# A change to a kernel

A Trainium2 kernel in raw Bass. Each change is traced through the code before it is run; then its result is given, and at the end why.

## The inputs

From the reference program:

~~~python
D_MODEL = 1024
BATCH = 1
SEQ = 256
DEPTH = 1
PLE_DIM = 256
D_POOL = 512
POOL_WINDOWS = (2, 4, 8, 16)
N_POOL_GROUPS = len(POOL_WINDOWS)
POOL_GROUP = D_POOL // N_POOL_GROUPS
D_ATTN = D_MODEL - D_POOL
N_HEADS = 8
HEAD_DIM = D_ATTN // N_HEADS
MOBA_BLOCK = 256
MOBA_TOPK = 3
Q_CHUNK = 32
NUM_BUCKETS = 32
MAX_DISTANCE = 128
D_FF = 2816
CONV_WIDTH = 3
EPS = 1e-6
D_IN = D_POOL + 3 * D_ATTN
DEPTH_2 = 2
N_MEM = 256
N_MIXERS = 3
HEAD_DIM_2 = 64
MIX_HEADS = 12
MIX_WIDTH = MIX_HEADS * HEAD_DIM_2
XA_HEADS = 4
XA_WIDTH = XA_HEADS * HEAD_DIM_2
OUT_IN = MIX_WIDTH + XA_WIDTH
ROPE_THETA = 500000.0
ROT_DIM = HEAD_DIM_2 // 4
LN_EPS = 1e-5
RMS_EPS = 1e-6
DEEPNORM_ALPHA = (2.0 * DEPTH_2) ** 0.25
DEEPNORM_BETA = (8.0 * DEPTH_2) ** -0.25
NSA_KV_HEADS = 4
NSA_GROUP = MIX_HEADS // NSA_KV_HEADS
NSA_KV_WIDTH = NSA_KV_HEADS * HEAD_DIM_2
CMP_LEN = 32
CMP_STRIDE = 16
CMP_HIDDEN = 128
SEL_BLOCK = 64
SEL_TOPK = 16
WINDOW = 512
NSA_QBLOCK = 32
MLA_Q_RANK = 256
def setup_inputs(seed=0):
    out = dict(first_inputs(seed))
    for name, value in second_inputs(seed + 1).items():
        if name != "x":
            out[name + "_2"] = value
    return out
def setup_inputs(seed=0):
    import zlib
    import numpy as np
    out = dict(_drawn_inputs(seed))
    spreads = {}
    factors = {'conv_b': 3.584,
     'nsa_cmp_pe_2': 6.227,
     'mla_q_norm_2': 8.0,
     'mla_kv_norm_2': 8.0,
     'moe_b_grp_2': 6.314,
     'moe_b_exp_2': 8.0}
    for name, (base, spread) in spreads.items():
        noise = np.random.default_rng([zlib.crc32(name.encode()), seed]).standard_normal(out[name].shape)
        drawn = base * np.exp(spread * noise) if base else spread * noise
        out[name] = __import__('jax').numpy.asarray(drawn.astype(out[name].dtype))
    for name, factor in factors.items():
        out[name] = (out[name] * factor).astype(out[name].dtype)
    return out
~~~

## The kernel

This version passes the check below. Parts that the changes do not touch are left out, as marked.

~~~python
from contextlib import ExitStack
import numpy as np
import concourse.bass as bass
from concourse import mybir
F32 = mybir.dt.float32
F32R = mybir.dt.float32r
I32 = mybir.dt.int32
ALU = mybir.AluOpType
ACT = mybir.ActivationFunctionType
AX = mybir.AxisListType
T, D = 256, 1024
KC = 8
BIG = 1.0e30
DFF = 2816
NJ = DFF // 128
ALPHA = 4.0 ** 0.25
CAP = 64
NCMP = 15
TWO_PI_INV = float(np.float32(1.0 / (2.0 * np.pi)))
MAGIC = float(1.5 * 2.0 ** 23)
def two_pi_parts():
    parts, rest = [], 2.0 * np.pi
    for _ in range(4):
        m, e = np.frexp(rest)
        p = np.ldexp(np.floor(m * 512.0) / 512.0, e)
        parts.append(float(p))
        rest -= p
    return parts
# ... lines 29 to 61 left out
C_ID, C_MASK, C_COK, C_INV, C_CNT, C_RANK, C_FLIP, C_UP, C_ONE, C_IOTA = 0, 128, 384, 414, 438, 502, 506, 634, 762, 890
C_TWO = C_IOTA + CAP
C_ALL = C_TWO + CAP
class Queue:
    def __init__(self, sem, serial=False):
        self.sem, self.count, self.ops, self.seen = sem, 0, [], {}
        self.serial = serial
    def wait(self, *toks):
        for tok in toks:
            if tok is None:
                continue
            if isinstance(tok, list):
                self.wait(*tok)
                continue
            sem, n = tok
            if self.seen.get(sem.name, 0) < n:
                self.seen[sem.name] = n
                self.ops.append(("wait", sem, n))
    def do(self, fn, *toks, inc=True):
        self.wait(*toks)
        if self.serial and self.count:
            self.wait((self.sem, self.count))
        if not inc:
            self.ops.append(("op", fn, None, 0))
            return None
        self.count += 1
        self.ops.append(("op", fn, self.sem, 1))
        return (self.sem, self.count)
    def dma(self, fn, sem, *toks):
        self.wait(*toks)
        self.ops.append(("op", fn, sem, 16))
# ... lines 93 to 111 left out
    def __init__(self, ap):
        self.ap, self.free = ap, []
        Place.made.append(self)
class Slot:
    def __init__(self, ap, sems):
        self.ap, self.halves = ap, [Place(ap[:, 0:2048]), Place(ap[:, 2048:4096])]
        for h, s in zip(self.halves, sems):
            h.sem, h.n = s, 0
    def give(self, toks):
        for h in self.halves:
            h.free = list(toks)
    free = property(None, give)
class Ring:
    def __init__(self, places):
        self.places, self.at = places, 0
    def take(self):
        p = self.places[self.at % len(self.places)]
        self.at += 1
        return p
def build(nc, ins, out, const, onehot, scratch):
    ctx = ExitStack()
    Place.made.clear()
    with ctx:
        def sb(name, shape, dt=F32):
            return ctx.enter_context(nc.sbuf_tensor(name, shape, dt))
        def sem(name):
            return ctx.enter_context(nc.semaphore(name))
        PE, V, S, G, SP = (Queue(sem(n)) for n in ("s_pe", "s_dve", "s_act", "s_pool", "s_sp"))
        G.serial = V.serial = S.serial = True
        banks = [Place(ctx.enter_context(nc.psum_tensor(f"ps{i}", [128, 512], F32))) for i in range(8)]
        work = Ring(banks[0:4])
        acc = banks[4:8]
        NSLOT = 5
        slots = []
        for i in range(NSLOT):
            if i == NSLOT - 2:
                with ExitStack() as same:
                    cuts = Ring([Place([same.enter_context(nc.sbuf_tensor(f"{n}{j}", [128, 1024], F32R))
                                        for n in ("phi", "plo")]) for j in range(4)])
            slots.append(Slot(sb(f"w{i}", [128, 4096]), (sem(f"s_wa{i}"), sem(f"s_wb{i}"))))
        wring, mring = Ring(slots[:NSLOT - 2]), Ring(slots)
        ahead = []
        def fetch(units):
            got = [stream(*u, halves=h) for u, h in units]
            ahead.extend(got)
        def fork(count, tok, short, long):
            queues = (PE, V, S, G, SP)
# ... lines 159 to 163 left out
            free = [list(p.free) for p in Place.made]
            n0, pre = [h.n for p in slots for h in p.halves], list(ahead)
            ends = []
            for path in (short, long):
# ... lines 168 to 171 left out
                for p, f in zip(Place.made, free):
                    p.free = list(f)
                for h, n in zip([h for p in slots for h in p.halves], n0):
                    h.n = n
                ahead[:] = pre
                path()
                ends.append(([(q.count, q.seen, q.ops) for q in queues], [h.n for p in slots for h in p.halves],
                             wring.at, mring.at, list(ahead)))
            assert ends[0][1:] == ends[1][1:]
            join = []
# ... lines 182 to 195 left out
        def stream(*parts, halves=False):
            if ahead:
                return ahead.pop(0)
            sl = (mring if halves else wring).take()
            toks = []
            for h, (dst, src) in zip(sl.halves, parts):
                SP.dma(lambda e, d=dst(sl.ap), s=src: e.dma_start(d, s), h.sem,
                       h.free if halves else [o.free for o in sl.halves])
                h.n += 16
                toks.append((h.sem, h.n))
            sl.free = []
            return sl, toks
        def cols(w, kc, n0, n):
            return (lambda a: a[:, 0:kc * n].rearrange("p (c n) -> p c n", c=kc),
                    w[:, n0:n0 + n].rearrange("(c p) n -> p c n", p=128))
        def wview(sl, kc, n):
            return sl.ap[:, 0:kc * n].rearrange("p (c n) -> p c n", c=kc)
        x = sb("x", [128, 2, D])
        with ExitStack() as same:
            hTr, yTr = (same.enter_context(nc.sbuf_tensor(n, [128, KC, T], F32R)) for n in ("hTr", "yTr"))
# ... lines 216 to 223 left out
        with ExitStack() as same:
            xgr = [same.enter_context(nc.sbuf_tensor(f"xgr{i}", [128, 2048], F32R)) for i in range(2)]
            whr = [same.enter_context(nc.sbuf_tensor(f"whr{i}", [128, 2, 512], F32R)) for i in range(4)]
            wlr = [same.enter_context(nc.sbuf_tensor(f"wlr{i}", [128, 2, 512], F32R)) for i in range(4)]
        with ExitStack() as same:
            h2h, h2l = (same.enter_context(nc.sbuf_tensor(n, [128, NJ, T], F32R)) for n in ("h2h", "h2l"))
# ... lines 230 to 243 left out
        def sm(n):
            a = small[:, sm_at[0]:sm_at[0] + n]
            sm_at[0] += n
            return a
        ar_at = [0]
        def ar(n):
            a = arena[:, ar_at[0]:ar_at[0] + n]
            ar_at[0] += n
            assert ar_at[0] <= 12360
            return a
        G_MIX, G_FFN, PSC, QN, KN, CW, CB = 0, 8, 16, 20, 22, 23, 89
# ... lines 255 to 283 left out
        NROWS = at
# ... lines 285 to 311 left out
        def gain(i, row, after=None):
            g = gains[i]
            G.dma(lambda e, a=g.ap, r=row: e.dma_start(a[:, :], r.partition_broadcast(128)), g.sem, g.free, after)
            g.n += 16
            g.free = []
            return g, (g.sem, g.n)
        half_pow = sm(8)
        k_pow = G.do(lambda e: e.memset(half_pow, -0.5))
        def rsqrt(dst, src, eps, scale, tok):
            a = V.do(lambda e: e.tensor_scalar(dst, src, scale, eps, ALU.mult, ALU.add), tok)
            n = src.shape[-1]
            return G.do(lambda e: e.tensor_tensor(dst, dst, half_pow[:, 0:n], ALU.pow), a, k_pow)
        sq = sm(8)
        rstd = sm(4)
        mean = sm(4)
        flip = [0]
        def evac(dst, src, tok, scale=None, eng=None):
            if eng is None:
                flip[0] ^= 1
                eng = "S" if flip[0] else "V"
            if eng == "S":
                if scale is None:
                    return S.do(lambda e: e.copy(dst, src), tok)
                return S.do(lambda e: e.mul(dst, src, scale), tok)
            if scale is None:
                return V.do(lambda e: e.tensor_copy(dst, src), tok)
            return V.do(lambda e: e.tensor_scalar(dst, src, scale, None, ALU.mult), tok)
        def evac2(dst, src, tok, scale=None):
            hi, lo = dst
            if scale is None:
                a = S.do(lambda e: e.copy(hi, src), tok)
                return V.do(lambda e: e.tensor_tensor(lo, src, hi.bitcast(F32), ALU.subtract), a)
            a = S.do(lambda e: e.mul(hi, src, scale), tok)
            return V.do(lambda e: e.scalar_tensor_tensor(lo, src, scale, hi.bitcast(F32), ALU.mult, ALU.subtract), a)
        plan, cutq = [], []
        def split():
            if not plan:
                return
            u = plan[0]
            if u["at"] == 0:
                u["sl"], u["wt"] = stream(*u["parts"])
            j, m, sl, pc = u["at"], u["m"], u["sl"], cuts.take()
            hi, lo = (a[:, 0:m] for a in pc.ap)
            src = sl.ap[:, j * m:j * m + m]
            a = S.do(lambda e: e.copy(hi, src), u["wt"], pc.free)
            k = V.do(lambda e: e.tensor_tensor(lo, src, hi.bitcast(F32), ALU.subtract), a, u["wt"])
            u["at"] += 1
            if u["at"] == u["n"]:
                sl.free = [k]
                plan.pop(0)
            cutq.append((pc, k))
        def start(units):
            plan.extend(dict(parts=p, m=m, n=n, at=0) for p, m, n in units)
            for _ in range(4):
                split()
        def by_cols(w, n0, n):
            return [cols(w, KC, n0, n)], 2 * n, KC // 2
        def three(out, l, r, first, last, group=False, inc=False):
            for i, (a, b) in enumerate(((0, 0), (0, 1), (1, 0))):
                d = PE.do(lambda e, a=a, b=b, i=i: e.matmul(out, l[a], r[b], start=first and i == 0, stop=last and i == 2,
                                                            skip_group_check=group), inc=inc and i == 2)
            return d
        def tok3(pair, ltok, n, use):
            bks = [work.take() for _ in range(2)]
            PE.wait(ltok, *[b.free for b in bks])
            for j in range(KC // 2):
                pc, k = cutq.pop(0)
                PE.wait(k)
                ds = []
                for t in range(2):
                    for q in range(2):
                        d = three(bks[t].ap[:, 0:n], [a[:, 2 * j + q, t * 128:t * 128 + 128] for a in pair],
                                  [a[:, q * n:q * n + n] for a in pc.ap], j == 0 and q == 0, j == 3 and q == 1, inc=q == 1)
                    ds.append(d)
                pc.free = [d]
                split()
            for t in range(2):
                bks[t].free = [use(t, bks[t].ap, ds[t])]
            return d
        def feat3(pair, ltok, n, chunk, use):
            bks = [work.take() for _ in range(2)]
            PE.wait(ltok, *[b.free for b in bks])
            for j in range(KC // 2):
                pc, k = cutq.pop(0)
                PE.wait(k)
                ds = []
                for c in range(2):
                    for h in range(2):
                        for q in range(2):
                            o = q * n + chunk(c, h)
                            d = three(bks[c].ap[:, h * 256:h * 256 + 256], [a[:, o:o + 128] for a in pc.ap],
                                      [a[:, 2 * j + q, :] for a in pair], j == 0 and q == 0 and h == 0,
                                      j == 3 and q == 1 and h == 1, True, inc=h == 1 and q == 1)
                    ds.append(d)
                pc.free = [d]
                split()
            for c in range(2):
                bks[c].free = [use(c, bks[c].ap, ds[c])]
            return d
        def pairs(c, h):
            return (2 * c + h) * 128
        def turn_row(t, src, dst, tok, eng=None):
            res = []
            for c in range(2):
# ... lines 416 to 429 left out
        def turn(src, dst, toks):
            return turn_row(0, src, dst, toks[0]) + turn_row(1, src, dst, toks[1])
        def rms_row(t, src, tok, g, gtok):
            a = S.do(lambda e: e.activation(z[:, t, :], src[:, t, :], ACT.Square, accum_out=sq[:, t:t + 1]), tok)
            r = rsqrt(rstd[:, t:t + 1], sq[:, t:t + 1], 1e-6, 1.0 / D, a)
            k = V.do(lambda e: e.scalar_tensor_tensor(
                z[:, t, :], src[:, t, :], rstd[:, t:t + 1], g.ap[:, :], ALU.mult, ALU.mult), r, gtok)
            g.free = [k]
            return k
        def lin_tok(lT, ltok, kcs, w, n0, n, use):
            sl, wt = stream(cols(w, kcs, n0, n))
            wv = wview(sl, kcs, n)
            for t in range(2):
# ... lines 443 to 450 left out
            return d
        def lin_feat(lT, ltok, kcs, w, n0, n, use):
            sl, wt = stream(cols(w, kcs, n0, n))
            wv = wview(sl, kcs, n)
            for c in range(n // 256):
# ... lines 456 to 464 left out
            return d
        def refill():
            while plan and len(cutq) < 4:
                split()
        def out_proj(pair, ltok, use, row):
            tok3(pair, ltok, 512, lambda t, b, tok: use(t, 0, b, tok))
# ... lines 471 to 484 left out
        def rms_add_row(t, g, gtok, tok):
            a = V.do(lambda e: e.tensor_reduce(sq[:, 4 + t:5 + t], ss4[:, t, :], AX.X, ALU.add), tok)
            r = rsqrt(rstd[:, 2 + t:3 + t], sq[:, 4 + t:5 + t], 1e-6, 1.0 / D, a)
            k = V.do(lambda e: e.scalar_tensor_tensor(
                z[:, t, :], z[:, t, :], rstd[:, 2 + t:3 + t], g.ap[:, :], ALU.mult, ALU.mult), r, gtok)
            g.free = [k]
            return V.do(lambda e: e.tensor_tensor(x[:, t, :], x[:, t, :], z[:, t, :], ALU.add), k)
        ss4 = sm(4).rearrange("p (t h) -> p t h", t=2)
        def keep_sq(t, hf, b, tok):
            a = V.do(lambda e: e.tensor_copy(z[:, t, hf * 512:hf * 512 + 512], b[:, :]), tok)
            jk = Lb.take()
            k = S.do(lambda e: e.activation(jk.ap[:, :], z[:, t, hf * 512:hf * 512 + 512], ACT.Square,
                                            accum_out=ss4[:, t, hf:hf + 1]), a, jk.free)
            jk.free = [k]
            return k
        st = sm(24).rearrange("p (t h s) -> p t h s", t=2, h=2)
        mvv = sm(4).rearrange("p (t s) -> p t s", t=2)
        def add_stats(t, hf, b, tok):
            a = V.do(lambda e: e.scalar_tensor_tensor(
                z[:, t, hf * 512:hf * 512 + 512], x[:, t, hf * 512:hf * 512 + 512], ALPHA, b[:, :],
                ALU.mult, ALU.add), tok)
            V.do(lambda e: e.bn_stats(st[:, t, hf, :], z[:, t, hf * 512:hf * 512 + 512]), a)
            return a
        ln = {}
        def ln_load(i, jn):
            ln[i, jn] = gain(0, ins["ln_g_2"][i, jn]), gain(1, ins["ln_b_2"][i, jn])
        def ln_row(t, i, jn):
            (gg, gt), (gb, bt) = ln[i, jn]
            a = V.do(lambda e: e.bn_aggr(mvv[:, t, :], st[:, t, :, :].rearrange("p h s -> p (h s)")))
            r = rsqrt(rstd[:, t:t + 1], mvv[:, t, 1:2], 1e-5, 1.0, a)
            k = V.do(lambda e: e.tensor_scalar(z[:, t, :], z[:, t, :], mvv[:, t, 0:1], rstd[:, t:t + 1],
                                               ALU.subtract, ALU.mult), r)
            k = V.do(lambda e: e.tensor_tensor(z[:, t, :], z[:, t, :], gg.ap[:, :], ALU.mult), k, gt)
            q = V if t else G
            k2 = q.do(lambda e: e.tensor_tensor(x[:, t, :], z[:, t, :], gb.ap[:, :], ALU.add), k, bt)
            gg.free, gb.free = [k], [*gb.free, k2]
            return k2
# ... lines 522 to 598 left out
        def pair_jobs(heads, make):
            jobs = []
            for h in range(heads):
                for t in range(2):
                    j = make(h, t)
                    j.update(t=t, half=h % 2, pair=h // 2, first=(h % 2 == 0 and t == 0), last=(h % 2 == 1 and t == 1))
                    jobs.append(j)
            return jobs
        def msk(t):
            return (mask[:, 128:256], 128) if t == 0 else (mask[:, 0:256], 256)
# ... lines 609 to 612 left out
            def keep_k(c, b, tok, i=i):
                k = evac(mkT[:, i, :, :], b[:, :].rearrange("p (c t) -> p c t", c=2), tok)
                T_mk.append(k)
                return k
            def keep_v(t, b, tok, i=i):
                k = evac(mv[:, i, t, :], b[:, 0:256], tok)
                T_mk.append(k)
                return k
# ... lines 621 to 629 left out
        w_in, w_up, w_down, w_n = ins["w_in"][0], ins["w_up"][0], ins["w_down"][0], ins["nsa_w_in_2"][0]
        start([by_cols(w_in, n0, 512) for n0 in (0, 512, 1024, 1536)]
              + [by_cols(ins["w_out"][0], n0, 512) for n0 in (0, 512)]
              + [([(lambda a, gv=gv: a[:, 0:4096].rearrange("p (c n) -> p c n", c=8)[:, :, gv * 256:gv * 256 + 256],
                    w_up[:, gv * DFF + u * 256:gv * DFF + u * 256 + 256].rearrange("(c p) n -> p c n", p=128))
                   for gv in range(2)], 1024, 4) for u in range(NJ // 2)]
              + [([(lambda a, n=n: a[:, 0:n * 1024].rearrange("p (c n) -> p c n", c=n),
                    w_down[u * 512:u * 512 + n * 128, :].rearrange("(c p) n -> p c n", p=128))], 1024, n)
                 for u, n in ((u, min(4, NJ - 4 * u)) for u in range(6))]
              + [by_cols(ins["w_ple_gate"][0], n0, 512) for n0 in (0, 512)]
              + [by_cols(w_n, c * 512, 512 if c < 5 else 36) for c in range(6)]
              + [by_cols(ins["w_out_2"][0], n0, 512) for n0 in (0, 512)])
        bk = work.take()
        PE.wait(T_early, T_cst, bk.free)
# ... lines 644 to 709 left out
        def keep(dst, key, scale=None):
            def use(c, b, tok):
                k = evac(dst[:, 2 * c:2 * c + 2, :], b[:, :].rearrange("p (c t) -> p c t", c=2),
                         tok, scale)
                toks[key].append(k)
                return k
            return use
# ... lines 717 to 719 left out
        def keep_vt(t, b, tok):
            k = evac(vt[:, t, :], b[:, :], tok)
            toks["v"].append(k)
            return k
        tok3((hTr, yTr), T_hT, 512, keep_vt)
        T_y = []
        def moba(h, t):
            w = 128 * (t + 1)
            r, c = 64 * (h % 2), h // 2
            bt = btab[:, h, 128:256] if t == 0 else btab[:, h, :]
            return dict(S=[(qT[r:r + 64, c, t * 128:t * 128 + 128], kT[r:r + 64, c, 0:w], w, bt, None)],
                        v=[[vt[:, s, h * 64:h * 64 + 64] for s in range(2)]])
        def moba_out(p, b, tok):
            k = evac2([yTr[:, 4 + p, :], hTr[:, 4 + p, :]], b[:, 0:256], tok)
            T_y.append(k)
            return k
# ... lines 736 to 768 left out
        def keep_y(t, hf, b, tok):
            k = keep_sq(t, hf, b, tok)
            yk.append(k)
            return k
        def row_y(t):
            T_h2.append(rms_row(t, x, rms_add_row(t, *g0, yk), *gf))
# ... lines 775 to 778 left out
        T_h2 += turn_row(1, z, (hTr, yTr), T_z[1])
        refill()
        g1 = gain(1, ins["g_ffn_post"][0])
        ar_at[0] = 0
# ... lines 783 to 820 left out
            def take(c, b, d, u=u, two=two):
                two.append((b, d, []))
                if c == 1:
                    conv(u, two)
                return two[c][2]
            feat3((hTr, yTr), T_h2, 512, lambda c, h: h * 256 + c * 128, take)
        bk = work.take()
        PE.wait((s_p, 16), bk.free)
        for q in range(4):
            d = PE.do(lambda e, b=bk.ap, q=q: e.transpose(
                b[:, q * 128:q * 128 + 128], pin[:, q % 2, (q // 2) * 128:(q // 2) * 128 + 128], ident), inc=(q == 3))
        T_pT = evac(pT, bk.ap[:, :].rearrange("p (c t) -> p c t", c=2), d)
        bk.free = [T_pT]
        PE.wait(*[b.free for b in acc])
        def down_rows(j, pc, k, outs):
            PE.wait(k, T_f[j])
            for o in outs:
                t, hf = o // 2, o % 2
                d = three(acc[o].ap[:, :], [a[:, j, t * 128:t * 128 + 128] for a in (h2h, h2l)],
                          [a[:, hf * 512:hf * 512 + 512] for a in pc.ap], j == 0, j == NJ - 1, inc=o == outs[-1])
            return d
        for j in range(NJ - 4):
            pc, k = cutq.pop(0)
            pc.free = [down_rows(j, pc, k, range(4))]
            split()
        pcs = [cutq.pop(0) for _ in range(4)]
        fk, T_x2 = [], []
        for t in range(2):
            for q, (pc, k) in enumerate(pcs):
                d = down_rows(NJ - 4 + q, pc, k, (2 * t, 2 * t + 1))
            for hf in range(2):
                fk.append(keep_sq(t, hf, acc[2 * t + hf].ap, d))
                acc[2 * t + hf].free = [fk[-1]]
            T_x2.append(rms_add_row(t, *g1, fk))
        for pc, _ in pcs:
            pc.free = [d]
        ln_load(0, 0)
        sl, wt = stream((lambda a: a[:, 0:2048].rearrange("p (c n) -> p c n", c=2),
                         ins["w_ple"][0].rearrange("(c p) n -> p c n", p=128)))
        wv = wview(sl, 2, 1024)
        for o in range(4):
            t, hf = o // 2, o % 2
            bk = work.take()
            PE.wait(bk.free, wt, T_pT)
            for k in range(2):
                d = PE.do(lambda e, b=bk.ap, k=k, t=t, hf=hf, wv=wv: e.matmul(
                    b[:, :], pT[:, k, t * 128:t * 128 + 128], wv[:, k, hf * 512:hf * 512 + 512],
                    start=(k == 0), stop=(k == 1)), inc=(k == 1))
            T_pl = S.do(lambda e, b=bk.ap, t=t, hf=hf: e.copy(pl[:, t, hf * 512:hf * 512 + 512], b[:, :]), d)
            bk.free = [T_pl]
        sl.free = [d]
        T_x2T = turn(x, (hTr, yTr), T_x2)
        refill()
        def keep_sg(t, hf, b, tok):
            k = S.do(lambda e: e.activation(sgm[:, t, hf * 512:hf * 512 + 512], b[:, :], ACT.Sigmoid), tok)
            return k
        out_proj((hTr, yTr), T_x2T, keep_sg, lambda t: None)
        refill()
        T_sg = (S.sem, S.count)
        T_x3 = []
        for o in range(4):
            t, hf = o // 2, o % 2
            hs = slice(hf * 512, hf * 512 + 512)
            a = V.do(lambda e, t=t, hs=hs: e.tensor_tensor(sgm[:, t, hs], sgm[:, t, hs], pl[:, t, hs], ALU.mult),
                     T_pl, T_sg)
            T_x3.append((V if t else G).do(lambda e, t=t, hs=hs: e.tensor_tensor(x[:, t, hs], x[:, t, hs], sgm[:, t, hs], ALU.add),
                             a, T_x2T))
        def cross(i, xqT, tok):
            def make(h, t):
                r, c = 64 * (h % 2), h // 2
                return dict(S=[(xqT[r:r + 64, c, t * 128:t * 128 + 128], mkT[r:r + 64, i, c, :], 256, None, None)],
                            v=[[mv[:, i, s, h * 64:h * 64 + 64] for s in range(2)]])
            def fin(p, b, tok2):
                k = evac2([yTr[:, 6 + p, :], hTr[:, 6 + p, :]], b[:, 0:256], tok2)
                T_y.append(k)
                return k
            attention(pair_jobs(4, make), [*tok, *T_mk], fin)
        def turn_cols(src, c0, chunks, dst, tok, scale=None, step=128, eng=None):
            res = []
            for c in range(0, chunks, 2):
                bk = work.take()
                PE.wait(bk.free, tok)
                m = min(2, chunks - c)
                for q in range(2 * m):
                    cc, t = c + q // 2, q % 2
                    a = src[:, t, c0 + cc * step:c0 + cc * step + 128]
                    d = PE.do(lambda e, b=bk.ap, q=q, a=a: e.transpose(b[:, q * 128:q * 128 + 128], a, ident),
                              inc=(q == 2 * m - 1))
                k = evac(dst[:, c:c + m, :], bk.ap[:, 0:m * 256].rearrange("p (c t) -> p c t", c=m), d, scale, eng)
                bk.free = [k]
                res.append(k)
            return res
        lg = sm(40).rearrange("p (t n) -> p t n", t=2)
        eg = sm(8).rearrange("p (t n) -> p t n", t=2)
        ohg = sm(8).rearrange("p (t n) -> p t n", t=2)
        oh1 = sm(8).rearrange("p (t n) -> p t n", t=2)
        oh2 = sm(8).rearrange("p (t n) -> p t n", t=2)
        le = sm(8).rearrange("p (t n) -> p t n", t=2)
        le2 = sm(8).rearrange("p (t n) -> p t n", t=2)
        w4 = sm(8).rearrange("p (t n) -> p t n", t=2)
        c4 = sm(8).rearrange("p (t n) -> p t n", t=2)
        r2 = [sm(2) for _ in range(5)]
# ... lines 923 to 925 left out
        def bc(a, n=4):
            return a.unsqueeze(2).broadcast_to([128, 2, n])
        def first_max(dst, src, mx, tok):
            a = V.do(lambda e: e.tensor_reduce(mx, src, AX.X, ALU.max), tok)
            a = V.do(lambda e: e.tensor_tensor(c4, src, bc(mx), ALU.is_equal), a)
            a = V.do(lambda e: e.tensor_tensor(c4, c4, rank, ALU.mult), a)
            a = V.do(lambda e: e.tensor_reduce(r2[4], c4, AX.X, ALU.max), a)
            return V.do(lambda e: e.tensor_tensor(dst, c4, bc(r2[4]), ALU.is_equal), a)
# ... lines 934 to 936 left out
        def moe(i, tok, after):
# ... lines 938 to 941 left out
            def unit(kind, ex):
                w = ins[{"g": "moe_w_gate_2", "u": "moe_w_up_2", "d": "moe_w_down_2"}[kind]][i, ex]
                n = w.shape[1]
                return [(lambda a, h=h: a[:, h * 2048:h * 2048 + 2048].rearrange("p (c n) -> p c n", n=n),
                         w[h * (w.shape[0] // 2):(h + 1) * (w.shape[0] // 2), :].rearrange("(c p) n -> p c n", p=128))
                        for h in range(2)]
# ... lines 948 to 953 left out
            def weights(kind, ex):
                assert todo.pop(0) == (kind, ex)
                sl, wt = stream(*unit(kind, ex), halves=True)
                return sl, wt, wview(sl, 4, 1024) if kind == "d" else wview(sl, KC, 512)
            parts, dn, cut = [], {}, [0]
            def split(eng=V):
                ex, r = divmod(cut[0], 8)
                if ex == 16:
                    return
                kind, j = "gu"[r // 4], r % 4
                cut[0] += 1
                if j == 0:
                    if kind == "u" and ex:
                        dn[ex - 1] = weights("d", ex - 1)
                    now[:] = weights(kind, ex)
                sl, wt, wv = now
                wt = wt[j // 2]
                pc = pieces.take()
                hi, lo = pc.ap
                src = wv[:, 2 * j:2 * j + 2, :]
                a = S.do(lambda e: e.copy(hi[:, :, :], src), wt, pc.free)
                k = eng.do(lambda e: e.tensor_tensor(lo[:, :, :], src, hi[:, :, :].bitcast(F32), ALU.subtract), a, wt)
                if j % 2:
                    sl.halves[j // 2].free = [k]
                parts.append((pc, k))
# ... lines 979 to 990 left out
            for _ in range(4):
                split(G)
            gate0, cut0 = tuple(now), [k for _, k in parts]
            bk = work.take()
# ... lines 995 to 1044 left out
            def short():
# ... lines 1046 to 1050 left out
                def places(e0, e1):
                    n = e1 - e0
                    for t in range(2):
                        io = cst[:, C_IOTA:C_IOTA + CAP].unsqueeze(1).broadcast_to([128, n, CAP])
                        pt = pos[:, t * 16 + e0:t * 16 + e1].unsqueeze(2).broadcast_to([128, n, CAP])
                        k = V.do(lambda e, t=t, io=io, pt=pt: e.tensor_tensor(P4[:, t, e0:e1, :], io, pt, ALU.is_equal), T_pos)
                    kP.append(k)
# ... lines 1058 to 1071 left out
                    def keep():
                        v = xg.ap.rearrange("p (e k h s) -> p h k e s", e=2, k=KC, h=2)
                        b4 = bk.ap[:, :].rearrange("p (c e s) -> p c e s", c=4, e=2)
                        part = [[v[:, h, 4 * hf:4 * hf + 4, ee, :] for h in range(2)] for ee in range(2)]
                        for ee, (hi, lo) in enumerate(part):
                            k = S.do(lambda e, hi=hi, ee=ee: e.copy(hi, b4[:, :, ee, :]), d, xg.free)
                        V.wait(k)
                        for ee, (hi, lo) in enumerate(part):
                            k = V.do(lambda e, hi=hi, lo=lo, ee=ee: e.tensor_tensor(
                                lo, b4[:, :, ee, :], hi.bitcast(F32), ALU.subtract))
                        bk.free = [k]
                        ks.append(k)
                    return keep
                def way_back(p):
                    bk, bt = ur.take(), bts.take()
                    PE.wait(bk.free, kG)
                    for t in range(2):
                        d = PE.do(lambda e, b=bk.ap, t=t: e.transpose(
                            b[:, t * 128:t * 128 + 128], Pg4[:, t, 2 * p:2 * p + 2, :].rearrange("p e s -> p (e s)"),
                            ident), inc=(t == 1))
                    kb = evac(bt.ap, bk.ap[:, 0:256], [d, *bt.free], eng="S")
                    bk.free = [kb]
                    bts_of[p] = (bt, kb)
# ... lines 1095 to 1121 left out
                def scatter(p, ye, ky, bt, kb):
                    PE.wait(ky, kb)
                    if p == 0:
                        PE.wait(*[b.free for b in acc])
                    for o in range(4):
                        t, hf = o // 2, o % 2
                        d = PE.do(lambda e, o=o, t=t, hf=hf: e.matmul(
                            acc[o].ap[:, :], bt.ap[:, t * 128:t * 128 + 128], ye.ap[:, hf * 512:hf * 512 + 512],
                            start=(p == 0), stop=(p == 7)), inc=(o == 3))
                    ye.free, bt.free = [d], [d]
# ... lines 1132 to 1140 left out
                for ex in range(16):
# ... lines 1142 to 1144 left out
                    for gv in range(2):
                        bk = ur.take()
                        PE.wait(bk.free)
                        for j in range(4):
# ... lines 1149 to 1158 left out
                            if gv == 0 or j < (3 if ex % 2 else 1):
                                split()
                            if prev is not None:
                                for _ in range((0, 1, 1, 2, 2, 1, 1, 0)[4 * gv + j]):
# ... lines 1163 to 1173 left out
                    elif ex % 2 == 0:
                        way_back(p)
                        if p:
                            scatter(p - 1, *ready[p - 1], *bts_of[p - 1])
                        split()
                        split()
                    split()
                    bk, hd, tm = ur.take(), hds1.take(), tms1.take()
                    PE.wait(bk.free)
# ... lines 1183 to 1221 left out
                                stop=(ex == 15 and f == 3)), inc=(f == 3 and o == 3))
                    sl.free = [d]
                    hd.free = [d]
                prev = None
                for ex in range(16):
                    hd = hds.take()
                    sg, gt_, wg = weights("g", ex) if ex else gate0
                    dw = weights("d", ex - 1) if ex else None
                    su, ut_, wu = weights("u", ex)
                    bk = work.take()
                    d = PE.do(lambda e, b=bk.ap, ex=ex: e.matmul(
                        b[:, 0:256], ident[0:16, ex:ex + 1].broadcast_to([16, 128]), gT[0:16, :],
                        start=True, stop=True), bk.free, T_gT)
                    gbc = gbcs.take()
                    kb = S.do(lambda e, b=bk.ap, g=gbc.ap: e.copy(g, b[:, 0:256]), d, gbc.free)
                    bk.free = [kb]
                    toks_h = []
                    for f in range(4):
                        bk = work.take()
                        PE.wait(bk.free, gt_, ut_)
                        for gv, wv in ((0, wg), (1, wu)):
                            for k in range(KC):
                                d = PE.do(lambda e, b=bk.ap, gv=gv, wv=wv, k=k, f=f: e.matmul(
                                    b[:, gv * 256:gv * 256 + 256], wv[:, k, f * 128:f * 128 + 128], hT[:, k, :],
                                    start=(k == 0), stop=(k == KC - 1)), inc=(gv == 1 and k == KC - 1))
                        tm = tms.take()
                        a = S.do(lambda e, b=bk.ap, t=tm.ap: e.activation(t, b[:, 0:256], ACT.Silu), d, tm.free)
                        a = V.do(lambda e, b=bk.ap, t=tm.ap: e.tensor_tensor(t, t, b[:, 256:512], ALU.mult), a)
                        bk.free = [a]
                        k = G.do(lambda e, t=tm.ap, g=gbc.ap, h=hd.ap, f=f: e.tensor_tensor(
                            h[:, f * 256:f * 256 + 256], t, g, ALU.mult), a, kb, hd.free)
                        tm.free = [k]
                        toks_h.append(k)
                    gbc.free = [k]
                    sg.free = su.free = [d] if ex else [d, *cut0]
                    if prev is not None:
                        down(*prev, *dw)
                    prev = (ex, hd, toks_h)
                down(*prev, *weights("d", 15))
                fetch([(u, False) for u in after])
            ends = fork(most_i, T_most, short, long)
            res = []
            for t in range(2):
                for hf in range(2):
                    acc[2 * t + hf].free = [add_stats(t, hf, acc[2 * t + hf].ap, ends)]
                res.append(ln_row(t, i, 1))
            if i == 0:
                ln_load(1, 0)
            return res
        T_y.clear()
        T_xT = turn(x, (hTr, yTr), [T_x3[0:2], T_x3[2:4]])
        refill()
        ar_at[0] = 0
        NP = 2600
        pj = ar(2 * NP).rearrange("p (t n) -> p t n", t=2)
        qT2 = ar(6 * T).rearrange("p (c t) -> p c t", c=6)
        xqT = ar(2 * T).rearrange("p (c t) -> p c t", c=2)
        ksT = ar(5 * T).rearrange("p (c t) -> p c t", c=5)
        kwT = ar(5 * T).rearrange("p (c t) -> p c t", c=5)
        kvf = ar(4 * T)
        kvX = [a[:, 0:5, :] for a in (hT, yT)]
        PcT = [z[:, h // 4, (h % 4) * T:(h % 4) * T + T] if h < 8 else kvf[:, (h - 8) * T:(h - 7) * T] for h in range(12)]
        PcT2 = [z[:, c // 2, (c % 2) * 512:(c % 2) * 512 + 512].rearrange("p (h t) -> p h t", h=2) if c < 4
                else kvf[:, (c - 4) * 512:(c - 3) * 512].rearrange("p (h t) -> p h t", h=2) for c in range(6)]
        tmp4 = [sm(96) for _ in range(4)]
        pv = []
        T_ar = T_x3
        for c in range(6):
            n = 512 if c < 5 else 36
            def keep_pj(t, b, tok, c=c, n=n):
                k = evac(pj[:, t, c * 512:c * 512 + n], b[:, 0:n], [tok, *T_ar])
                pv.append(k)
                return k
            tok3((hTr, yTr), T_xT, n, keep_pj)
        T_kc = []
        for kv in range(2):
            X, done = kvX[kv], []
            done.append(G.do(lambda e, X=X: e.memset(X[:, 4, :], 0.0), pv))
            done.append(G.do(lambda e, X=X, kv=kv: e.tensor_copy(X[:, 4, 0:32:2], peT[:, kv * 16:kv * 16 + 16]), T_peT))
            for c in range(0, 5, 2):
                bk = work.take()
                PE.wait(bk.free, pv)
                m = min(2, 5 - c)
                for q in range(2 * m):
                    c0 = 704 + kv * 256 + (c + q // 2) * 64
                    d = PE.do(lambda e, b=bk.ap, q=q, c0=c0: e.transpose(
                        b[:, q * 128:q * 128 + 128], pj[:, q % 2, c0:c0 + 128], ident), inc=(q == 2 * m - 1))
                w = bk.ap[:, 0:m * 256].rearrange("p (c t) -> p c t", c=m)
                lo = 1 if c == 0 else 0
                k = S.do(lambda e, X=X, c=c, m=m, w=w, lo=lo: e.copy(X[0:64, c + lo - 1:c + m - 1, :], w[0:64, lo:m, :]), d)
                if c < 4:
                    k = S.do(lambda e, X=X, c=c, w=w: e.copy(X[64:128, c:c + 2, 0:T - 1], w[64:128, :, 1:T]))
                bk.free = [k]
                done.append(k)
            done.append(G.do(lambda e, X=X: e.memset(X[64:128, 0:4, T - 1:T], 0.0)))
            T_kc.append(done)
        for t in range(2):
            h12 = pj[:, t, 0:768].rearrange("p (h d) -> p h d", h=12)
            tq = [a.rearrange("p (h d) -> p h d", h=12) for a in tmp4]
            k = rope(h12[:, :, 0:8], h12[:, :, 8:16], t, 0, 8, [12], tq, [*pv, d])
            for b0 in (1280, 1792):
                h4 = pj[:, t, b0:b0 + 256].rearrange("p (h d) -> p h d", h=4)
# ... lines 1324 to 1414 left out
            for q in range(4):
                h, t = 2 * c + q // 2, q % 2
                d = PE.do(lambda e, b=bk.ap, q=q, h=h, t=t: e.transpose(
                    b[0:NCMP, q * 128:q * 128 + 128], pc[t][:, h, :], ident), inc=(q == 3))
            T_PcT = evac(PcT2[c][0:NCMP, :, :],
                         bk.ap[0:NCMP, :].rearrange("p (h t) -> p h t", h=2), d)
            bk.free = [T_PcT]
            pv.append(T_PcT)
        def nsa(h, t):
            mk, w = msk(t)
            r, c, kv = 64 * (h % 2), h // 2, h // 3
            q = qT2[r:r + 64, c, t * 128:t * 128 + 128]
            return dict(
                S=[(q, ksT[r:r + 64, kv + 1 - h % 2, 0:w], w, mk, sgt[:, t, 3 * h + 1:3 * h + 2]),
                   (q, kwT[r:r + 64, kv + 1 - h % 2, 0:w], w, mk, sgt[:, t, 3 * h + 2:3 * h + 3])],
                v=[[pj[:, s, 1536 + kv * 64:1536 + kv * 64 + 64] for s in range(2)],
                   [pj[:, s, 2048 + kv * 64:2048 + kv * 64 + 64] for s in range(2)]],
                extra=[(kcm[1][0:NCMP, kv, :], PcT[h][0:NCMP, t * 128:t * 128 + 128])])
        def mix_out(p, b, tok):
            k = evac2([yTr[:, p, :], hTr[:, p, :]], b[:, 0:256], tok)
            T_y.append(k)
            return k
        V.wait(T_gate)
        attention(pair_jobs(12, nsa), [*T_q, *T_ks, *T_kw, *pv, *T_cm, *T_kc], mix_out)
        cross(0, xqT, T_xq)
        def join(i):
            def use(t, hf, b, tok):
                return add_stats(t, hf, b, tok)
            res = []
            out_proj((yTr, hTr), list(T_y), use, lambda t: res.append(ln_row(t, i, 0)))
            ln_load(i, 1)
            return res
        T_xa = join(0)
        T_mixed = list(T_xa)
        ar_at[0] = 0
        hds = Ring([Place(ar(1024)) for _ in range(2)])
        gbcs = Ring([Place(ar(256)) for _ in range(2)])
        tms = Ring([Place(ar(256)) for _ in range(3)])
        gT = ar(256)
        xgs = Ring([Place(a[:, :]) for a in xgr])
        pieces = Ring([Place(a) for a in zip(whr, wlr)])
        yes = Ring([Place(yT[:, 4 * i:4 * i + 4, :].rearrange("p c t -> p (c t)")) for i in range(2)])
        six = [Place(t.ap[:, h:h + 256]) for t in Tb.places for h in (0, 256)]
        bts, hds1, tms1 = Ring(six[0:3]), Ring(six[3:5]), Ring(six[5:6])
        w_m = ins["mla_w_in_2"][0]
        u_uq = (lambda a: a[:, 0:2304].rearrange("p (c n) -> p c n", c=2),
                ins["mla_w_uq_2"][0].rearrange("(c p) n -> p c n", p=128))
        u_ukv = (lambda a: a[:, 0:1536], ins["mla_w_ukv_2"][0])
        T_xb = moe(0, T_xa, [[cols(w_m, KC, 0, 512)], [cols(w_m, KC, 512, 160)], [cols(ins["w_out_2"][1], KC, 0, 512)]])
        T_y.clear()
        T_xT = turn(x, (hTr, yTr), T_xb)
        start([by_cols(w_m, 0, 512), by_cols(w_m, 512, 160)] + [by_cols(ins["w_out_2"][1], n0, 512) for n0 in (0, 512)])
        ar_at[0] = 0
        pm = ar(2 * 672).rearrange("p (t n) -> p t n", t=2)
        cqT = ar(2 * T).rearrange("p (c t) -> p c t", c=2)
        ckT = ar(T).rearrange("p (c t) -> p c t", c=1)
        xqT2 = ar(2 * T).rearrange("p (c t) -> p c t", c=2)
        hf_ = hT[:, :, :].rearrange("p c t -> p (c t)")
        qks = [Ring([Place(a.rearrange("p (t h d) -> p t h d", t=2, h=4)) for a in (ar(768), hf_[:, k * 768:k * 768 + 768])])
               for k in range(2)]
        trq = [ar(64).rearrange("p (h d) -> p h d", h=4) for _ in range(4)]
        vm = ar(2 * 768).rearrange("p (t h d) -> p t h d", t=2, h=12)
        qT3 = ar(12 * T).rearrange("p (h t) -> p h t", h=12)
        kT3 = ar(12 * T).rearrange("p (h t) -> p h t", h=12)
        assert ar_at[0] <= 12360
        pv2 = []
        for n0, n in ((0, 512), (512, 160)):
            def keep_pm(t, b, tok, n0=n0, n=n):
                k = evac(pm[:, t, n0:n0 + n], b[:, 0:n], [tok, *T_xb])
                pv2.append(k)
                return k
            tok3((hTr, yTr), T_xT, n, keep_pm)
        sqm = sm(4).rearrange("p (n t) -> p n t", n=2)
        rsm = sm(4).rearrange("p (n t) -> p n t", n=2)
        jk = Lb.take()
        S.wait(jk.free)
        for t in range(2):
            for n, (c0, w) in enumerate(((0, 256), (256, 128))):
                a = S.do(lambda e, t=t, n=n, c0=c0, w=w: e.activation(
                    jk.ap[:, 0:w], pm[:, t, c0:c0 + w], ACT.Square, accum_out=sqm[:, n, t:t + 1]), pv2)
        jk.free = [a]
        r0 = rsqrt(rsm[:, 0, :], sqm[:, 0, :], 1e-6, 1.0 / 256, a)
        r1 = rsqrt(rsm[:, 1, :], sqm[:, 1, :], 1e-6, 1.0 / 128, a)
        for t in range(2):
            V.do(lambda e, t=t: e.tensor_scalar(pm[:, t, 0:256], pm[:, t, 0:256], rsm[:, 0, t:t + 1], None, ALU.mult), r0)
            kn = V.do(lambda e, t=t: e.tensor_scalar(pm[:, t, 256:384], pm[:, t, 256:384], rsm[:, 1, t:t + 1], None,
                                                     ALU.mult), r1)
        tr = [tmp4[i][:, 0:16] for i in range(4)]
        for t in range(2):
            kr = rope(pm[:, t, 384:400], pm[:, t, 400:416], t, 8, 24, [], tr, pv2)
        T_xq2 = turn_cols(pm, 416, 2, xqT2, pv2, -0.125)
        T_cq = []
        bk = work.take()
        PE.wait(bk.free, kn)
        for q in range(4):
            d = PE.do(lambda e, b=bk.ap, q=q: e.transpose(
                b[:, q * 128:q * 128 + 128], pm[:, q % 2, (q // 2) * 128:(q // 2) * 128 + 128], ident), inc=(q == 3))
        for c in range(2):
            k = V.do(lambda e, b=bk.ap, c=c: e.tensor_scalar(
                cqT[:, c, :], b[:, c * 256:c * 256 + 256], colv[:, QN + c:QN + c + 1], None, ALU.mult), d)
        bk.free = [k]
        T_cq.append(k)
# ... lines 1517 to 1584 left out
        def mla(h, t):
            mk, w = msk(t)
            return dict(S=[(qT3[0:96, h, t * 128:t * 128 + 128], kT3[0:96, h, 0:w], w, mk, None)],
                        v=[[vm[:, s, h, :] for s in range(2)]])
# ... lines 1589 to 1598 left out
        def _(e):
            SP.emit(e)
        @block.tensor
        def _(e):
            PE.emit(e)
        @block.vector
        def _(e):
            V.emit(e)
        @block.scalar
        def _(e):
            S.emit(e)
        @block.gpsimd
        def _(e):
            G.emit(e)
_INS = ["x", "p", "rel_bias", "g_mix_pre", "g_mix_post", "g_ffn_pre", "g_ffn_post", "w_in", "w_pool", "pool_scale",
        "w_out", "w_up", "conv_w", "conv_b", "w_down", "w_ple", "w_ple_gate", "mem_2", "positions_2", "nsa_w_in_2",
        "nsa_cmp_pe_2", "nsa_cmp_w1_2", "nsa_cmp_w2_2", "mla_w_in_2", "mla_q_norm_2", "mla_w_uq_2",
        "mla_kv_norm_2", "mla_w_ukv_2", "mem_w_kv_2", "w_out_2", "ln_g_2", "ln_b_2", "moe_w_grp_2", "moe_b_grp_2",
        "moe_w_exp_2", "moe_b_exp_2", "moe_w_gate_2", "moe_w_up_2", "moe_w_down_2"]
def kernel(**inputs):
# ... lines 1619 to 1624 left out
    def give(name, a):
        arrays[name] = a
        return nc.dram_tensor(name, a.shape, _mybir.dt.from_np(a.dtype), kind="ExternalInput").ap()
# ... lines 1628 to 1631 left out
    scratch = nc.dram_tensor("bias_rows", (8, 384), F32, kind="Internal").ap()
    out = nc.dram_tensor("out", (1, T, D), F32, kind="ExternalOutput").ap()
# ... lines 1634 to 1637 left out
~~~

## The check

Each version is built for the chip and then run in the instruction-level simulator with its race detector on. The run must end, and the outputs must be finite and agree with the reference within bounds. A version can fail by a data race, a semaphore race, a deadlock, NaN or inf, wrong values, a read of memory that it has not written, or a refusal by the build. The simulator fills memory that was never written with NaN and refuses most reads of bytes that still belong to an earlier tile.

## Change 1, to the kernel above

~~~diff
--- before.py
+++ after.py
@@ -360,9 +360,9 @@
                 sl.free = [k]
                 plan.pop(0)
             cutq.append((pc, k))
-        def start(units):
+        def start(units, ahead=4):
             plan.extend(dict(parts=p, m=m, n=n, at=0) for p, m, n in units)
-            for _ in range(4):
+            for _ in range(ahead):
                 split()
         def by_cols(w, n0, n):
             return [cols(w, KC, n0, n)], 2 * n, KC // 2
@@ -869,6 +869,8 @@
             T_pl = S.do(lambda e, b=bk.ap, t=t, hf=hf: e.copy(pl[:, t, hf * 512:hf * 512 + 512], b[:, :]), d)
             bk.free = [T_pl]
         sl.free = [d]
+        split()
+        split()
         T_x2T = turn(x, (hTr, yTr), T_x2)
         refill()
         def keep_sg(t, hf, b, tok):
@@ -1269,6 +1271,8 @@
                 ln_load(1, 0)
             return res
         T_y.clear()
+        split()
+        split()
         T_xT = turn(x, (hTr, yTr), [T_x3[0:2], T_x3[2:4]])
         refill()
         ar_at[0] = 0
@@ -1462,8 +1466,9 @@
         u_ukv = (lambda a: a[:, 0:1536], ins["mla_w_ukv_2"][0])
         T_xb = moe(0, T_xa, [[cols(w_m, KC, 0, 512)], [cols(w_m, KC, 512, 160)], [cols(ins["w_out_2"][1], KC, 0, 512)]])
         T_y.clear()
+        start([by_cols(w_m, 0, 512), by_cols(w_m, 512, 160)] + [by_cols(ins["w_out_2"][1], n0, 512) for n0 in (0, 512)], 2)
         T_xT = turn(x, (hTr, yTr), T_xb)
-        start([by_cols(w_m, 0, 512), by_cols(w_m, 512, 160)] + [by_cols(ins["w_out_2"][1], n0, 512) for n0 in (0, 512)])
+        refill()
         ar_at[0] = 0
         pm = ar(2 * 672).rearrange("p (t n) -> p t n", t=2)
         cqT = ar(2 * T).rearrange("p (c t) -> p c t", c=2)
~~~

### Trace

1. Hunks in order.
 - `start` gains a parameter `ahead=4`, the count of initial `split()` calls.
 - Two `split()` calls go in before `T_x2T = turn(...)`. They touch `cuts`, `cutq`, `plan`, a `wring` slot and the S, V and SP queues.
 - Two `split()` calls go in before `T_xT = turn(x, ..., [T_x3[0:2], T_x3[2:4]])`, touching the same objects.
 - After `moe(0, ...)`, `start(..., 2)` moves ahead of `turn`, and `refill()` follows it.

2. Does the parameter hide the list `ahead` from `stream`? The name is local to `start`. `stream` is a separate closure over the list in `build`, so `if ahead: return ahead.pop(0)` still sees the list. This closes.

3. Ring arithmetic. `cuts` has 4 Places (phi0/plo0 to phi3/plo3). `split` takes the next Place in turn, waits on `pc.free` before it overwrites that Place, and appends to `cutq`. It does not reset `pc.free`; only a consumer sets `pc.free = [d]`. So no more than 4 pieces may be outstanding, which is what `len(cutq) < 4` in `refill` protects.

4. Second hunk. The down loop runs j = 0..17, popping one and splitting one, so `cutq` holds the pieces for j = 18..21. `pcs = [cutq.pop(0) for _ in range(4)]` empties it, and `for pc, _ in pcs: pc.free = [d]` precedes the new calls. The new splits bring `cutq` from 0 to 2, and the later `refill()` brings it to 4. Could the S copy block `turn`? It waits for the `w_ple_gate` DMA, whose slot was freed by a V token of an earlier `w_down` unit, and for the finished down matmuls. No cycle forms, and the bytes are free.

5. Third hunk: how long is `cutq` there? Part of `out_proj` is left out, but right after its call stands `refill()`. `plan` then still holds `w_n` (6 units of 4 pieces) and `w_out_2`, so `refill` ends with at least 4 entries. Between it and the hunk come the `T_x3` operations and definitions; no printed line pops. With exactly 4, the two calls make 6.

6. Places by number, calling the `w_n` pieces n0, n1, ... and the Place of n0 P0.
 - Before the hunk: n0..n3 in P0..P3, each `free` naming only the earlier gate-weight matmuls.
 - New splits: n4 into P0 and n5 into P1. Their waits are `u["wt"]` of unit 1 and that old `pc.free`. Neither names a read of n0 or n1, which have not been read.
 - The refill after `turn` sees 6 and does nothing.

7. First trip of `tok3((hTr, yTr), T_xT, n, keep_pj)`, j=0: it pops (P0, k of n0). Is this read a race with the copy of n4? `T_xT` comes from evacuations queued after those splits. The body of `turn_row` is left out, so its exact engines stay open. If they cover the V work, the read is ordered but receives n4, a piece of columns 512..1023 where 0..511 is due. That alone gives wrong values.

8. Still j=0: after the matmuls `split()` takes P2 for n6. Its S copy writes phi2, waiting on unit 1's DMA and P2's stale `free`, both independent of the coming read. On the PE queue, j=2 pops (P2, k of n2) and reads phi2 and plo2 after `PE.wait(k)` with n2's old token. Does anything order the two? S serial order covers S alone. `T_xT` orders PE only behind the turn. The evacuation `use(t, ...)` that waits for PE comes after all four splits in program order. Nothing orders n6's S write, or its V subtraction into plo2, against the PE read of P2.

9. Middle and last trips: j=1 writes n7 into P3 while j=3 is due to read P3. The surplus of two persists through the six `w_n` calls, as every trip pops one and splits one. In this first call the stale `free` is what S waits on each time.

10. Last hunk: `start(..., 2)` cuts two pieces of the fetched `w_m`, and `refill` adds two. `cuts` overlays slots 3 and 4. If `mring` begins at 0, the 48 weights end with u14 in 3, g15 in 4, d14 in 0, u15 in 1 and d15 in 2. In the long path S's last Silu follows the PE reads of g15; in the short path the u15 copies wait on pieces consumed after g15's V reads. The join lines are left out. No fault is shown here.

11. Weighing: the third hunk overfills a four-place ring. It yields wrong operands in P0 and P1 and, in the first `w_n` call, unordered S/V writes against PE reads of P2 and P3. The detector should meet the unordered pair well before outputs are compared, so a data race is the forecast, with wrong values second.

Verdict before the run: it fails with a data race (chance of passing: 3 in 100).

### Result

The version failed with a data race.

~~~text
RaceCondition: Single-core race (core 0)
WRITE(phi2) without proper synchronization with prior op READ(phi2) which is DVE instruction #329, but this WRITE is only synchronized with DVE instructions through #328.
Prior Instruction I-11005 : DVE TensorTensor wait:S[s_dve]>=312 out=[dt.float32r@plo2_set:[[1024, 128], [1, 1024]]] in=[dt.float32@w0_set:[[4096, 128], [1, 1024]], dt.float32@phi2_set:[[1024, 128], [1, 1024]]] op=AluOpType.subtract  update:S[s_dve]++1
Current Instruction I-14952 : ACT TensorCopy wait:S[s_act]>=243 out=[dt.float32r@phi2_set:[[1024, 128], [1, 1024]]] in=[dt.float32@w1_set:[[4096, 128], [1, 1024]]]  update:S[s_act]++1
~~~

## Trying a fix

Steps 5 and 6 found it. The 98 pieces before n0 put n0 in phi2/plo2: DVE #329 (I-11005) subtracts n0 from w0, and ACT I-14952 copies n4 from w1, ordered only through #328. The third hunk's extra calls exceed four; the repair must keep four.

~~~diff
--- before.py
+++ after.py
@@ -1272,6 +1272,4 @@
             return res
         T_y.clear()
-        split()
-        split()
         T_xT = turn(x, (hTr, yTr), [T_x3[0:2], T_x3[2:4]])
         refill()
~~~

The refill after out_proj already holds four pieces ahead of this turn, so n4 again waits until tok3 has popped n0 and set its free token. The earlier cutting at the other two places stays: there cutq goes from 0 to 2, then 4. The remaining risk is the last hunk, whose first two pieces overlay slot 4 after moe. Earlier waits appear to order the last reads of g15, though the join is not printed. Chance of passing: 90 in 100.

The patched version passed the check.

The run confirms that the patched version passes, last hunk included; it was not run on a chip. Deleting both calls cures the overfill and gives up no cutting ahead here, since `refill()` has already queued four pieces. One phrase above is loose: DVE #329 does not subtract n0 from w0, it subtracts n0's high part, held in phi2, from n0's data in w0. No run tested the second or last hunk alone. The four pieces queued here and the waits after `moe` rest partly on left-out lines. Another place to mend is `split`, which has no bound of its own.

## Why change 1 failed

`split` waits on the weight DMA and `pc.free`, which a consumer sets only after reading the Place. Before the change, the `len(cutq) < 4` test and the pop before each split protected these lines. The rule comes from the code and the message. A chip would be harmed too (not run): engines are ordered only by semaphores, as the Trainium skill's overview states, and the product for n0 would likely read n4's data.

The trace in hindsight. The forecast was right. Step 5 decided it: four pieces plus two in a four-place ring.

Step 6's "which have not been read" is true of PE only: the V subtraction queued by `split` for n0 and for n1 reads the high part. Steps 7 and 8 looked for the race at PE's reads. The reported pair comes earlier, on the Place that step 7 charged only with wrong values. Step 8's "Its S copy writes phi2" is false: with n0 in phi2, n6 goes to phi0. Its race with PE is likely, but no run shows it.

Step 9's "the stale `free` is what S waits on each time" is false if it means the old gate-weight tokens: those hold at j=0 and j=1, while at j=2 and j=3 the tokens set at j=0 and j=1 apply. Those newer tokens still do not cover the coming PE reads for n4 and n5.

Step 7 left `turn_row` open. Step 10 guessed the start of `mring`; the patched version keeps that hunk and passes, so the simulator found no fault in it, whatever that start is. The surplus is gone there, and with it the wrong operands.

To carry over. When a prefetch call is added to a ring whose places are freed only by a consumer, count the outstanding pieces at that point and check that the place's free token covers, directly or through what its consumer waited for, all readers of its current contents, the engine that made the low part included.
